# A change to a kernel

A Trainium2 kernel in Tile. Each change is traced through the code before it is run; then its result is given, and at the end why.

## The inputs

From the reference program:

~~~python
D_MODEL = 1024
BATCH = 1
SEQ = 512
DEPTH = 2
GRID_W = 64
CTX_LEN = 256
D_MIX = D_MODEL
N_MIXERS = 4
GROUP_W = D_MIX // N_MIXERS
N_PARTS = 10
D_IN = N_PARTS * GROUP_W
CONV_A_K = 31
DIFF_HEADS = 4
DIFF_DQK = GROUP_W // (2 * DIFF_HEADS)
DIFF_DV = 2 * DIFF_DQK
ROPE_HALF = DIFF_DQK // 2
ROPE_BASE = 10000.0
Q_BLOCK = 128
CHUNK = 128
SG_GROUPS = 4
SG_DIM = GROUP_W // SG_GROUPS
CONV_D_K = 3
D_FF = 4 * D_MODEL
EPS = 1e-6
kernel_name = 'hybrid_parallel_group_dit_block'
_drawn_inputs = setup_inputs
def setup_inputs(seed: int = 0) -> dict:
    key = jax.random.key(seed)
    ks = jax.random.split(key, 32)
    def nrm(k, shape, scale):
        return jax.random.normal(k, shape, jnp.float32) * scale
    def gain(k, shape):
        return 1.0 + nrm(k, shape, 0.05)
    return {
        'x': nrm(ks[0], (BATCH, SEQ, D_MODEL), 1.0),
        'c': nrm(ks[1], (BATCH, D_MODEL), 1.0),
        'ctx': nrm(ks[2], (BATCH, CTX_LEN, D_MODEL), 1.0),
        'c_ctx': nrm(ks[3], (D_MODEL,), 1.0),
        'ada_w': nrm(ks[4], (DEPTH, D_MODEL, 6 * D_MODEL), 0.5 * D_MODEL ** -0.5),
        'ada_b': nrm(ks[5], (DEPTH, 6 * D_MODEL), 0.01),
        'norm1_g': gain(ks[6], (DEPTH, D_MODEL)),
        'norm2_g': gain(ks[7], (DEPTH, D_MODEL)),
        'w_in': nrm(ks[8], (DEPTH, D_MODEL, D_IN), D_MODEL ** -0.5),
        'conv_a_w': nrm(ks[9], (DEPTH, CONV_A_K, GROUP_W), CONV_A_K ** -0.5),
        'conv_a_b': nrm(ks[10], (DEPTH, GROUP_W), 0.01),
        'ln_a_g': gain(ks[11], (DEPTH, GROUP_W)),
        'ln_a_b': nrm(ks[12], (DEPTH, GROUP_W), 0.01),
        'lam_q1': nrm(ks[13], (DEPTH, DIFF_DQK), 0.1),
        'lam_k1': nrm(ks[14], (DEPTH, DIFF_DQK), 0.1),
        'lam_q2': nrm(ks[15], (DEPTH, DIFF_DQK), 0.1),
        'lam_k2': nrm(ks[16], (DEPTH, DIFF_DQK), 0.1),
        'subln_g': gain(ks[17], (DEPTH, DIFF_DV)),
        'sg_ln_g': gain(ks[18], (DEPTH, GROUP_W)),
        'sg_ln_b': nrm(ks[19], (DEPTH, GROUP_W), 0.01),
        'sg_w': nrm(ks[20], (DEPTH, SG_GROUPS, CHUNK, CHUNK), CHUNK ** -0.5),
        'sg_b': gain(ks[21], (DEPTH, SG_GROUPS, CHUNK)),
        'conv_d_w': nrm(ks[22], (DEPTH, CONV_D_K, GROUP_W), CONV_D_K ** -0.5),
        'w_out': nrm(ks[23], (DEPTH, D_MIX, D_MODEL), D_MIX ** -0.5),
        'mlp_w1': nrm(ks[24], (DEPTH, D_MODEL, D_FF), D_MODEL ** -0.5),
        'mlp_w2': nrm(ks[25], (DEPTH, D_FF, D_MODEL), D_FF ** -0.5),
        'final_g': gain(ks[26], (D_MODEL,)),
    }
def setup_inputs(seed=0):
    import zlib
    import numpy as np
    out = dict(_drawn_inputs(seed))
    spreads = {}
    factors = {'conv_a_b': 8.0,
     'ln_a_g': 7.343,
     'ln_a_b': 64.0,
     'lam_q1': 8.0,
     'lam_k1': 27.147,
     'lam_q2': 8.0,
     'lam_k2': 8.0,
     'subln_g': 7.619,
     'sg_ln_g': 8.0,
     'sg_ln_b': 64.0,
     'sg_b': 7.574,
     'norm2_g': 3.571}
    for name, (base, spread) in spreads.items():
        noise = np.random.default_rng([zlib.crc32(name.encode()), seed]).standard_normal(out[name].shape)
        drawn = base * np.exp(spread * noise) if base else spread * noise
        out[name] = __import__('jax').numpy.asarray(drawn.astype(out[name].dtype))
    for name, factor in factors.items():
        out[name] = (out[name] * factor).astype(out[name].dtype)
    return out
~~~

## The kernel

This version passes the check below. Parts that the changes do not touch are left out, as marked.

~~~python
import heapq
import math
from contextlib import ExitStack
import concourse.bass as bass
import concourse.tile as tile
from concourse import mybir
from concourse._compat import with_exitstack
F32 = mybir.dt.float32
F32R = mybir.dt.float32r
BF16 = mybir.dt.bfloat16
AF = mybir.ActivationFunctionType
ALU = mybir.AluOpType
AX = mybir.AxisListType
PSUM = bass.MemoryType.PSUM
D = 1024
NL = 512
NC = 256
NT = NL + NC
DEPTH = 2
EPS = 1e-6
NBUF = 45
NPAD = 5
PADW = 15 + NL + 15 + NC + 15
RESERVE = 2
POOL_TAPS = 12
N_ATT = 12
ADA_GAP = (6000.0, 6000.0, 6000.0)
X_PAD = 3
N_MORE = 4
SPILL = (4, 5, 6)
SAVE_GAP = 4000.0
POOL_K = (1, 3, 5, 7)
RES_MOD = 2
SLACK = 0.0
CTX_LAG = 1
START = (0, "x", 4, 5, 1, "w", "c", 6, 7, 2, 8, 9, 3, 10, 11)
ROW0 = ("vp", "vv", "vp", "vv", "vp", "vv", "vp", "vv")
N_WT = 3
N_RAW, N_ARAW = 2, 3
S_G1, S_G2, S_CAW, S_CAB, S_LAG, S_LAB, S_CDW, S_SUB, S_ADAB = 0, 8, 16, 78, 80, 82, 84, 90, 91
N_SMALL = 91 + 48
GELU_C = 0.044715
GELU_S = math.sqrt(2.0 / math.pi)
SQ_D = 32.0 ** -0.5
K_OUT = [0, 1, 4, 5, 6, 7, 2, 3]
PRIO = {
    "weight_split": 1, "pe_main": 50, "ada_row": 45, "ada_rest": 45,
    "conv_dve": 30, "conv_pool": 30, "conv_norm": 20,
    "ev_aval": 10, "ev_agate": 10, "ev_cg": 10, "ev_xin": 10, "ev_bg": 3, "ev_u": 12, "ev_sv": 12, "ev_v": 8, "ev_qk": 8,
    "attention": 9, "attn_sub": 9, "attn_unit": 8, "attn_pv": 7, "attn_norm": 6,
    "residual": 10, "residual_ap": 14, "split_y": 2, "norm_third": 4, "norm_split": 3, "on_pool": 3, "affine": 3,
    "ev_ff": 10, "two": 14, "final_norm": 3, "group": 1, "ada_start": 2, "ada_turn": 1, "startup": 20, "cond_bcast": 7,
}
HAM_NS, HAM_COLS = 10240 / 3, 3060
class Ev:
    def __init__(self):
        self.t = None
        self.waiting = []
class Plan:
    def __init__(self):
        self.now = 0.0
        self.heap = []
        self.seq = 0
        self.prio = {}
        self.cols = {}
        self.current = 0
        self.asked = {e: [] for e in ("pe", "dve", "act", "pool")}
        self.taken = {e: False for e in self.asked}
        self.serving = {e: False for e in self.asked}
        self.taken["dma"] = False
        self.clock = {"pe": 0.0, "dve": 0.0, "act": 0.0, "pool": 0.0, "dma": 1700.0}
    def spawn(self, gen, at=None, prio=None):
        if gen not in self.prio:
            self.prio[gen] = PRIO.get(gen.__name__, self.current) if prio is None else prio
        self.seq += 1
        heapq.heappush(self.heap, (self.now if at is None else at, self.seq, gen))
    def op(self, eng, ns, lat=70.0):
        t = max(self.now, self.clock[eng]) + ns
        self.clock[eng] = t
        self.taken[eng] = False
        return t + lat
    def pe(self, cols, ns):
        w = int(max(self.now, self.clock["pe"]) / HAM_NS)
        if self.cols.get(w - 1, 0) < HAM_COLS:
            ns *= 2
        self.cols[w] = self.cols.get(w, 0) + cols
        return self.op("pe", ns, 150)
    def turn(self, eng):
        q = self.asked[eng]
        if not q and not self.taken[eng] and self.clock[eng] <= self.now:
            self.taken[eng] = True
            return
        ev = Ev()
        self.seq += 1
        heapq.heappush(q, (self.current, self.seq, ev))
        if not self.serving[eng]:
            self.serving[eng] = True
            self.spawn(self.serve(eng), prio=0)
        yield ev
    def serve(self, eng):
        while self.asked[eng]:
            if self.clock[eng] > self.now:
                yield self.clock[eng]
                continue
            if not self.taken[eng]:
                self.taken[eng] = True
                self.fire(heapq.heappop(self.asked[eng])[2])
            yield self.now
        self.serving[eng] = False
    def fire(self, ev, t=None):
        ev.t = self.now if t is None else max(t, self.now)
        for g in ev.waiting:
            self.spawn(g, ev.t)
        ev.waiting = []
    def run(self):
        while self.heap:
            t, _, g = heapq.heappop(self.heap)
            self.now = max(self.now, t)
            self.current = self.prio[g]
            try:
# ... lines 121 to 125 left out
            if isinstance(r, Ev):
                if r.t is None:
                    r.waiting.append(g)
                else:
                    self.spawn(g, max(r.t, self.now))
            else:
                self.spawn(g, max(r, self.now))
class Res:
    def __init__(self, plan, n, reserve=0, name=""):
        self.plan, self.free, self.reserve, self.name = plan, n, reserve, name
        self.queue = []
    def get(self, n=1, long=False):
        ev = Ev()
        self.queue.append((n, long, ev))
        self.serve()
        return ev
    def serve(self):
        rest = []
        for n, long, ev in self.queue:
            if self.free - n >= (self.reserve if long is True else int(long)):
                self.free -= n
                self.plan.fire(ev)
            else:
                rest.append((n, long, ev))
        self.queue = rest
    def put(self, n=1, at=None):
        def g():
            yield self.plan.now if at is None else at
            self.free += n
            self.serve()
        self.plan.spawn(g())
@with_exitstack
def hybrid_dit_kernel(
# ... lines 159 to 161 left out
    ctxT: bass.AP,
    ccol: bass.AP,
    ada0: bass.AP,
    adaT: bass.AP,
    small: bass.AP,
    fing: bass.AP,
    sgc: bass.AP,
    lamp: bass.AP,
    rope: bass.AP,
    ident: bass.AP,
    w_in: bass.AP,
    wo1: bass.AP,
# ... lines 174 to 177 left out
):
    nc = tc.nc
    P = Plan()
    const = ctx.enter_context(tc.tile_pool(name="const", bufs=1))
    ring = ctx.enter_context(tc.tile_pool(name="ring", bufs=3))
    pool = ctx.enter_context(tc.tile_pool(name="pool", bufs=NBUF))
    tiny = ctx.enter_context(tc.tile_pool(name="tiny", bufs=3))
    psp = ctx.enter_context(tc.tile_pool(name="psp", bufs=2, space=PSUM))
    ps1 = ctx.enter_context(tc.tile_pool(name="ps1", bufs=1, space=PSUM))
# ... lines 187 to 192 left out
    r_ring = Res(P, 3, name="ring")
    r_acc = Res(P, 2, name="acc")
    r_s = Res(P, 2, name="s")
    r_T = Res(P, 1, name="T")
    r_pv = Res(P, 1, name="pv")
    def buf(shape, dt=F32, name="buf"):
        return pool.tile(shape, dt, tag="u", name=name)
    def pad(name, dt=F32):
        return pool.tile([128, PADW], dt, tag="pad", bufs=NPAD, name=name)
    def bits(ap):
        return ap.bitcast(F32)
    def width(ap):
        n = 1
        for d in ap.shape[1:]:
            n *= d
        return n
    def v_tt(out, in0, in1, op):
        yield from P.turn("dve")
        nc.vector.tensor_tensor(out=out, in0=in0, in1=in1, op=op)
        return P.op("dve", 68 + 1.042 * width(out))
    def v_stt(out, in0, s, in1, op0, op1):
        yield from P.turn("dve")
        nc.vector.scalar_tensor_tensor(out=out, in0=in0, scalar=s, in1=in1, op0=op0, op1=op1)
        return P.op("dve", 130 + 1.042 * width(out))
    def v_ts(out, in0, s1, s2, op0, op1=None, psum=False):
        yield from P.turn("dve")
        if op1 is None:
            nc.vector.tensor_scalar(out=out, in0=in0, scalar1=s1, scalar2=None, op0=op0)
        else:
            nc.vector.tensor_scalar(out=out, in0=in0, scalar1=s1, scalar2=s2, op0=op0, op1=op1)
        return P.op("dve", 68 + (1.042 if psum else 0.52) * width(out))
    def v_copy(out, in_):
        yield from P.turn("dve")
        nc.vector.tensor_copy(out, in_)
        return P.op("dve", 68 + 0.52 * width(out))
    def act(out, in_, func, bias=None, scale=1.0, accum=None):
        kw = {}
        ptr = 0
        if bias is not None:
            kw["bias"] = bias
            ptr += 1
        if not isinstance(scale, float):
            ptr += 1
        if accum is not None:
            kw["accum_out"] = accum
            ptr += 1
        yield from P.turn("act")
        nc.scalar.activation(out=out, in_=in_, func=func, scale=scale, **kw)
        return P.op("act", 70 + 0.834 * width(out) + 70 * ptr)
    def a_copy(out, in_):
        yield from P.turn("act")
        nc.scalar.copy(out, in_)
        return P.op("act", (95 if width(out) > 600 else 55) + 0.834 * width(out))
    def p_tt(out, in0, in1, op):
        yield from P.turn("pool")
        nc.gpsimd.tensor_tensor(out=out, in0=in0, in1=in1, op=op)
        return P.op("pool", 100 + 2.16 * width(out) if op != ALU.pow else 300 + 165 * width(out))
    def p_ts(out, in0, s1, s2, op0, op1):
        yield from P.turn("pool")
        nc.gpsimd.tensor_scalar(out=out, in0=in0, scalar1=s1, scalar2=s2, op0=op0, op1=op1)
        return P.op("pool", 100 + 1.1 * width(out))
    def mm(out, lhsT, rhs, start, stop, ns=None):
        yield from P.turn("pe")
        nc.tensor.matmul(out, lhsT, rhs, start=start, stop=stop)
        n = width(out)
        passes = 1 if lhsT.dtype == F32R else 4
        return P.pe(n * passes, ns or max(n, 120) * passes / 2.4 + 2.5)
    def dma(out, in_, eng=None):
        (eng or nc.sync).dma_start(out=out, in_=in_)
        return P.op("dma", max(width(out) * 1.43, 60), 2300)
    id_sb = const.tile([128, 128], F32, name="id_sb")
    few = const.tile([128, 9], F32, name="few")
    ones, halves, mhalf, mean_w = few[:, 0:2], few[:, 2:4], few[:, 4:8], few[:, 8:9]
    fin_sb = const.tile([128, 8], F32, name="fin_sb")
    sc = const.tile([128, 8, 2], F32, name="sc")
    cbt = [const.tile([128, D], F32, name=f"cbt{s}") for s in range(2)]
    sm = [const.tile([128, N_SMALL], F32, name=f"sm{l}") for l in range(DEPTH)]
    md = [const.tile([128, 2, 48], F32, name=f"md{l}") for l in range(DEPTH)]
    gain1 = [const.tile([128, 2, 8], F32, name=f"gain1_{l}") for l in range(DEPTH)]
    gain2 = [const.tile([128, 2, 8], F32, name=f"gain2_{l}") for l in range(DEPTH)]
    fl = [const.tile([128, 6], F32, name=f"fl{l}") for l in range(DEPTH)]
    neglam, subg, lah = ([f[:, a:b] for f in fl] for a, b in ((0, 1), (1, 2), (2, 6)))
    caw = [sm[l][:, S_CAW:S_CAW + 62] for l in range(DEPTH)]
    X = {}
    xev = {}
    dram = ctx.enter_context(tc.tile_pool(name="dram", bufs=1, space=bass.MemoryType.DRAM))
    ysave = dram.tile([128, 8, NT], F32, name="ysave")
    xsave = dram.tile([128, 8, NL], F32, name="xsave")
    qk_dram = {(l, p): dram.tile([2, 3, 128, NT], F32, name=f"qk{l}{p}") for l in range(DEPTH) for p in range(2)}
    ev_cb = Ev()
    xp = {"n": NPAD}
    def x_get(k):
        return r_pad.get() if k >= 8 - xp["n"] else r_buf.get(1, True)
    def x_tile(k):
        return pad(f"x{k}") if k >= 8 - xp["n"] else buf([128, NT], name=f"x{k}")
    def x_put(t=None):
        r_pad.put(xp["n"], t)
        r_buf.put(8 - xp["n"], t)
        xp["n"] = X_PAD
    def cond_bcast():
        for s in range(2):
            for half in range(2):
                yield r_acc.get()
                p_ = acc_tile("acc", "cb")
                for j in range(4):
                    t = yield from mm(p_[:, j * 128:(j + 1) * 128], sc[:, half * 4 + j, s:s + 1].to_broadcast([128, 128]), id_sb,
                           True, True)
                yield t
                t = yield from a_copy(cbt[s][:, half * 512:(half + 1) * 512], p_)
                r_acc.put(1, t)
        P.fire(ev_cb, t)
    k_ev = [Ev() for _ in range(8)]
    k_left = [2] * 8
    def k_ready(k, t):
        k_left[k] -= 1
        if not k_left[k]:
            P.fire(k_ev[k], t)
    def ada_start():
        for b in range(4):
            yield r_acc.get()
            pm = acc_tile("acc", "am")
            for k in range(8):
                while not a0_q:
                    yield a0_ev[0]
                raw, t, n = a0_q[0]
                yield t
                a0_q.pop(0)
                t = yield from mm(pm[0:2, 0:256], sc[:, k, :], raw, k == 0, k == 7)
                r_att.put(n, t)
            P.spawn(ada_turn(b, pm, t))
    a0_q = []
    a0_ev = [Ev()]
    a0_done = Ev()
    def start_load(xl):
        def scale(b):
            for k in range(0, 8, 3):
                n = min(3, 8 - k)
                yield r_att.get()
                raw = buf([128, n, 256], name="a0")
                t = dma(raw, ada0[b, :, k:k + n])
                for j in range(n):
                    a0_q.append((raw[:, j], t, int(j == n - 1)))
                ev, a0_ev[0] = a0_ev[0], Ev()
                P.fire(ev)
        def shift(k):
            yield r_araw.get()
            raw = ring.tile([128, D], F32, tag="raw", bufs=N_RAW + N_ARAW, name="raw")
            P.spawn(row_start(k, raw, dma(raw, adaT[0, k])))
        for what in START:
            if what == "x":
                for k in range(8):
                    P.fire(xl[0][k], dma(X[k][:, 0:NL], xT[:, k]))
            elif what == "c":
                for k in range(8):
                    P.fire(xl[1][k], dma(X[k][:, NL:NT], ctxT[:, k]))
            elif what == "w":
                P.spawn(weight_loader())
                yield P.now + 1.0
            elif what < 4:
                yield from scale(what)
            else:
                yield from shift(what - 4)
        P.fire(a0_done)
    def row_start(k, raw, t):
        yield t
        yield ev_cb
        yield from row_work(0, k, ROW0[k], raw)
        t = yield from v_tt(md[0][:, :, k:k + 1], md[0][:, :, k:k + 1],
                            sm[0][:, S_ADAB + k:S_ADAB + k + 1].unsqueeze(1).to_broadcast([128, 2, 1]), ALU.add)
        k_ready(k, t)
    def ada_turn(b, pm, t):
        yield t
        yield r_buf.get()
        m2 = buf([2, 256], name="m2")
        t = yield from a_copy(m2, pm[0:2, 0:256])
        r_acc.put(1, t)
        yield t
        yield r_T.get()
        tp = acc_tile("T", "mt")
        for j in range(2):
            t = yield from mm(tp[:, 2 * j:2 * j + 2], m2[:, j * 128:(j + 1) * 128], id_sb[0:2, 0:2], True, True)
        r_buf.put(1, t)
        yield t
        v = tp[:, 0:4].rearrange("p (j s) -> p s j", j=2)
        r = 8 + 2 * b
        t = yield from v_tt(md[0][:, :, r:r + 2], v,
                 sm[0][:, S_ADAB + r:S_ADAB + r + 2].unsqueeze(1).to_broadcast([128, 2, 2]), ALU.add)
        r_T.put(1, t)
        t = yield from v_stt(gain1[0][:, :, 2 * b:2 * b + 2], md[0][:, :, r:r + 2], 1.0,
                  sm[0][:, S_G1 + 2 * b:S_G1 + 2 * b + 2].unsqueeze(1).to_broadcast([128, 2, 2]), ALU.add, ALU.mult)
        for j in range(2):
            k_ready(2 * b + j, t)
    nc.vector.memset(mhalf, -0.5)
    nc.scalar.activation(out=ones, in_=mhalf[:, 0:2], func=AF.Tanh)
    nc.scalar.dma_start(out=sc, in_=ccol)
    nc.scalar.dma_start(out=id_sb, in_=ident)
    for l in range(DEPTH):
        nc.scalar.dma_start(out=sm[l], in_=small[l])
    nc.scalar.dma_start(out=fin_sb, in_=fing)
    nc.vector.memset(ones, 1.0)
    nc.vector.memset(mean_w, 1.0 / 256.0)
    nc.vector.memset(halves, 0.0)
    nc.vector.memset(halves[0:64, 0:1], 1.0)
    nc.vector.memset(halves[64:128, 1:2], 1.0)
    def ada_row(l, r, engs, done):
        yield ev_cb
        yield r_araw.get()
        raw = ring.tile([128, D], F32, tag="raw", bufs=N_RAW + N_ARAW, name="raw")
        yield dma(raw, adaT[l, r])
        P.fire(done, (yield from row_work(l, r, engs, raw)))
    def row_work(l, r, engs, raw):
        yield r_buf.get()
        dump = buf([128, D], BF16, name="dump")
        t1 = P.now
        for s, e in enumerate(engs):
            if e == "v":
                yield from P.turn("dve")
                nc.vector.tensor_tensor_reduce(
                    out=dump, in0=raw, in1=cbt[s], op0=ALU.mult, op1=ALU.add, scale=1.0, scalar=0.0,
                    accum_out=md[l][:, s, r:r + 1])
                t = P.op("dve", 1140, 160)
                t1 = max(t1, t)
                yield t
            else:
                t = yield from p_tt(raw, raw, cbt[s], ALU.mult)
                yield t
                t = yield from act(raw, raw, AF.Copy, accum=md[l][:, s, r:r + 1])
                t1 = max(t1, t)
                yield t
        r_araw.put(1, t1)
        r_buf.put(1, t1)
        return t1
    def ada_fin(l, a, b, streams):
        for s in streams:
            yield from v_tt(md[l][:, s, a:b], md[l][:, s, a:b], sm[l][:, S_ADAB + a:S_ADAB + b], ALU.add)
            for p, g, dst in ((1, S_G1, gain1), (4, S_G2, gain2)):
                lo, hi = max(a, 8 * p), min(b, 8 * p + 8)
                if lo < hi:
                    yield from v_stt(dst[l][:, s, lo - 8 * p:hi - 8 * p], md[l][:, s, lo:hi], 1.0,
                          sm[l][:, g + lo - 8 * p:g + hi - 8 * p], ALU.add, ALU.mult)
        return P.clock["dve"] + 70
    def layer_consts(l, lam_sb):
        lam_init = 0.8 - 0.6 * math.exp(-0.3 * l)
        pr = lam_sb[:, DEPTH + l, 0:2]
        yield from v_tt(pr, lam_sb[:, l, 0:4:2], lam_sb[:, l, 1:4:2], ALU.mult)
        sm2 = tiny.tile([128, 2], F32, tag="lsm", bufs=1, name="lsm")
        yield from P.turn("dve")
        nc.vector.tensor_reduce(out=sm2, in_=pr, axis=AX.X, op=ALU.add)
        P.op("dve", 140)
        ex = tiny.tile([128, 2], F32, tag="lex", bufs=1, name="lex")
        yield from act(ex, sm2, AF.Exp)
        yield from v_tt(neglam[l], ex[:, 1:2], ex[:, 0:1], ALU.subtract)
        yield from v_ts(neglam[l], neglam[l], -lam_init, None, ALU.add)
        yield from v_ts(caw[l], sm[l][:, S_CAW:S_CAW + 62], 0.5, None, ALU.mult)
        yield from v_ts(lah[l], sm[l][:, S_LAG:S_LAG + 4], 0.5, None, ALU.mult)
        yield from v_ts(subg[l], sm[l][:, S_SUB:S_SUB + 1], 1.0 - lam_init, None, ALU.mult)
    order = []
    wev = []
    wt_ = {}
    def weight_loader():
        for i in range(len(order)):
            yield r_raw.get()
            raw = ring.tile([128, D], F32, tag="raw", bufs=N_RAW + N_ARAW, name="raw")
            t = dma(raw, order[i])
            P.spawn(weight_split(i, raw, t))
            while i - state["split"] > 1:
                yield state["split_ev"]
            if i == 1:
                yield a0_done
    state = {"split": -1, "split_ev": Ev()}
    split_turn = {}
    def weight_split(i, raw, t):
# ... lines 465 to 468 left out
        wh = ring.tile([128, 8, 128], F32R, tag="wh", name="wh")
        whf = wh.rearrange("p k m -> p (k m)")
        wl = ring.tile([128, 8, 128], F32R, tag="wl", name="wl")
# ... lines 472 to 481 left out
    def chunk():
        i = nxt["i"]
        nxt["i"] += 1
        return i
    def mm3(out, wh, wl, ah, al, start, stop):
        yield from mm(out, wh, ah, start, False)
        yield from mm(out, wh, al, False, False)
        return (yield from mm(out, wl, ah, False, stop))
    class Act:
        def __init__(self):
            self.hi = self.lo = self.made = None
            self.ev = [Ev(), Ev(), Ev()]
        def make(self, name):
            self.hi = buf([128, NT], F32R, name=name + "h")
            self.lo = buf([128, NT], F32R, name=name + "l")
    def thirds(t0, n):
        return range(t0 // 256, (t0 + n) // 256)
    def proj(p_, off, units, acts, t0, n):
        for k, ((wh, wl, j), a) in enumerate(zip(units, acts)):
            for s in thirds(t0, n):
                if a.ev[s].t is None or a.ev[s].t > P.now:
                    yield a.ev[s]
            t = yield from mm3(p_[:, t0 - off:t0 - off + n], wh[:, j], wl[:, j], a.hi[:, t0:t0 + n], a.lo[:, t0:t0 + n],
                    k == 0, k == len(units) - 1)
        return t
    def pair(cs, acts, spans, done):
        ps = []
        for c in cs:
            yield wev[c]
            yield r_s.get()
            ps.append(acc_tile("s", "pair"))
        for t0, n in spans:
            ts = [0.0, 0.0]
# ... lines 515 to 526 left out
    def units_of(i):
        wh, wl = wt_[i]
        return [(wh, wl, j) for j in range(8)]
    def acc_tile(kind, name="acc"):
        if kind == "s":
            return psp.tile([128, 1024], F32, tag="s", name=name)
        if kind == "acc":
            return psp.tile([128, 512], F32, tag="acc", name=name)
        return ps1.tile([128, 512], F32, tag=kind, name=name)
    r_ps = {"s": r_s, "acc": r_acc, "T": r_T, "pv": r_pv}
    def token_rstd(st, nb, scale):
        v = tiny.tile([128, 4], F32, tag="rs", name="rs")
        t = yield from v_ts(v[:, 0:nb], st, scale, EPS, ALU.mult, ALU.add, True)
        yield t
        r = tiny.tile([128, 4], F32, tag="rr", name="rr")
        t = yield from p_tt(r[:, 0:nb], v[:, 0:nb], mhalf[:, 0:nb], ALU.pow)
        yield t
        return r
    def rms_bcast(a, n, scale, kind):
        nb = n // 128
        yield r_T.get()
        st = acc_tile("T", "st")
        for b in range(nb):
            t = yield from mm(st[:, b:b + 1], a[:, b * 128:(b + 1) * 128], ones[:, 0:1], True, True)
        yield t
        r = yield from token_rstd(st[:, 0:nb], nb, scale)
        r_T.put(1)
        yield r_ps[kind].get()
        rb = acc_tile(kind, "rb")
        for b in range(nb):
            t = yield from mm(rb[:, b * 128:(b + 1) * 128], r[:, b:b + 1].to_broadcast([128, 128]), id_sb, True, True)
        yield t
        return rb
    def sum_squares(src, evs, n, eng):
        a = None
        for k, ev in enumerate(evs):
            yield ev
            yield r_buf.get()
            sq = buf([128, n], name="sq")
            t = yield from act(sq, src(k), AF.Square)
            yield t
            if a is None:
                a = sq
            else:
                t = yield from (v_tt if eng == "v" else p_tt)(a, a, sq, ALU.add)
                r_buf.put(1, t)
        yield t
        return a
    def norm_tiles(h, ss, t0, n, s, gain, shift, mod_ev, kind, pool_k=()):
# ... lines 576 to 581 left out
        def tile_done(t):
            left[0] -= 1
            if not left[0]:
                r_buf.put(1, t)
        def make(k):
            if h[k].made is None:
                h[k].made = Ev()
                yield r_buf.get(2, 12)
                h[k].make("h")
                P.fire(h[k].made)
            yield h[k].made
        def on_dve():
            for k in range(8):
                if k not in pool_k:
                    yield mod_ev[k]
                    yield from make(k)
                    yield r_buf.get()
                    u = buf([128, n], name="nu")
                    t = yield from v_stt(u, X[k][:, t0:t0 + n], gain[:, s, k:k + 1], a, ALU.mult, ALU.mult)
                    tile_done(t)
                    P.spawn(norm_split(h[k], u, t0, n, shift[:, s, k:k + 1], t))
                    yield t
        def on_pool():
            for k in pool_k:
                yield mod_ev[k]
                yield from make(k)
                yield r_buf.get()
                u = buf([128, n], name="nu")
                t = yield from p_tt(u, X[k][:, t0:t0 + n], a, ALU.mult)
                tile_done(t)
                P.spawn(affine(k, u, t))
                yield t
        def affine(k, u, t):
            yield t
            t = yield from act(u, u, AF.Identity, bias=shift[:, s, k:k + 1], scale=gain[:, s, k:k + 1])
            yield t
            yield from split(h[k], t0, n, u)
            r_buf.put(1)
        if pool_k:
            P.spawn(on_pool())
        yield from on_dve()
    def norm_split(hk, u, t0, n, sh, t):
        yield t
        t = yield from act(hk.hi[:, t0:t0 + n], u, AF.Identity, bias=sh)
        yield t
        t = yield from v_stt(hk.lo[:, t0:t0 + n], u, sh, bits(hk.hi[:, t0:t0 + n]), ALU.add, ALU.subtract)
        r_buf.put(1, t)
        for q in thirds(t0, n):
            P.fire(hk.ev[q], t)
    def split(a, t0, n, src):
        t = yield from a_copy(a.hi[:, t0:t0 + n], src)
        yield t
        t = yield from v_tt(a.lo[:, t0:t0 + n], src, bits(a.hi[:, t0:t0 + n]), ALU.subtract)
        for q in thirds(t0, n):
            P.fire(a.ev[q], t)
        yield t
    def gelu2(z, n):
        yield r_buf.get()
        sq = buf([128, n], name="gsq")
        t = yield from act(sq, z, AF.Square)
        yield t
        t = yield from v_stt(sq, sq, 1.0 / GELU_C, z, ALU.add, ALU.mult)
        yield t
        t = yield from act(sq, sq, AF.Tanh, scale=GELU_S * GELU_C)
        yield t
        t = yield from v_stt(z, sq, 1.0, z, ALU.add, ALU.mult)
        r_buf.put(1, t)
        yield t
    W_ORDER = [("cm", 0, 0), ("cm", 1, 0), ("cm", 0, 1), ("cm", 1, 1), ("tm", 6, 0), ("cm", 5, 0), ("cm", 5, 1),
               ("tm", 4, 0), ("cm", 2, 0), ("cm", 3, 0), ("cm", 8, 0), ("cm", 9, 0), ("cm", 7, 0),
               ("cm", 8, 1), ("cm", 9, 1), ("cm", 2, 1), ("cm", 3, 1), ("cm", 7, 1)]
    for l in range(DEPTH):
        for kind, part, hf in W_ORDER:
            order.append(w_in[l, part * 2 + hf])
# ... lines 656 to 666 left out
    wev.extend(Ev() for _ in order)
    def free_ring(i):
        wt_.pop(i)
        r_ring.put(1, P.clock["pe"])
    class Layer:
        pass
    def mixers(L):
# ... lines 674 to 696 left out
        alc = {(p, hf): Ev() for p in range(10) for hf in range(2)}
        def ev_aval(hf, p_, t0, n, put=r_acc.put):
            t = yield from a_copy(z[0, hf][:, t0:t0 + n], p_[:, 0:n])
            put(1, t)
            yield t
        def ev_agate(hf, p_, t0, n, put=r_acc.put):
            if t0 == 0:
                yield r_pad.get()
# ... lines 705 to 732 left out
        def conv_dve(hf):
# ... lines 734 to 737 left out
            for j in range(31 - POOL_TAPS):
                w_ = caw[l][:, hf * 31 + j:hf * 31 + j + 1]
                if j == 0:
                    t = yield from v_ts(ca[:, 0:wd], gp[:, 0:wd], w_, sm[l][:, S_CAB + hf:S_CAB + hf + 1], ALU.mult, ALU.add)
                else:
                    t = yield from v_stt(ca[:, 0:wd], gp[:, j:j + wd], w_, ca[:, 0:wd], ALU.mult, ALU.add)
# ... lines 744 to 773 left out
        def conv_norm():
# ... lines 775 to 780 left out
            for t0, n, o in src:
                yield r_pv.get()
                mp = acc_tile("pv", "mean")
                for i in range(2):
                    t = yield from mm(mp[:, 0:n], mean_w.to_broadcast([128, 128]), L.cy[i][:, o:o + n], i == 0, i == 1)
                yield t
                for i in range(2):
# ... lines 788 to 862 left out
        def stacks(pair):
            src = [qk_dram[l, pair][i].bitcast(F32R) for i in range(2)]
            for hs in range(4):
                yield r_buf.get(2)
                st = [buf([96, NT], F32R, name=nm) for nm in ("qs", "ks")]
                for i, w in enumerate((full, NT)):
                    yield from P.turn("pool")
                    nc.gpsimd.dma_start(out=st[i][:, 0:w], in_=src[i][:, 32 * hs:32 * hs + 32, 0:w])
                    t = P.op("pool", 1030, 2900)
                L.stk[pair][hs] = st
                if hs % 2:
                    P.fire(L.stk_ev[pair, hs // 2], t)
        def ev_v(bp, blks, p_):
            if bp == 0:
                yield r_buf.get(2, True)
                L.v = [buf([128, 3, 256], name=f"v{i}") for i in range(2)]
            for i in range(2):
                b = blks[bp + i]
                t = yield from a_copy(L.v[b // 3][:, b % 3], p_[:, i * 256:(i + 1) * 256])
                P.fire(L.v_ev[b], t)
            r_acc.put(1, t)
            yield t
        r_e = Res(P, 3, name="e")
        r_wt = Res(P, N_WT, name="wt")
        def attn_sub(pair, hh, sub, qt, k0, kn, e, su, done):
# ... lines 888 to 895 left out
            mx = tiny.tile([128, 2], F32, tag="mx", name="mx")
# ... lines 897 to 904 left out
        def attn_unit(pair, hh, qt, k0, kn, wt, qi, done):
# ... lines 906 to 908 left out
            su = tiny.tile([128, 4], F32, tag="su", bufs=5, name="su")
# ... lines 910 to 976 left out
        def more_units():
            yield L.w_done
            yield r_buf.get(N_MORE, True)
            r_att.put(N_MORE)
            r_e.put(N_MORE // 2)
            P.fire(L.more_ev)
        def stack_free(done):
            for ev in done:
                yield ev
            r_buf.put(8)
# ... lines 987 to 1036 left out
        def ev_cg(hf, p_, t0, n):
            t = yield from a_copy(z[8, hf][:, t0:t0 + n], p_[:, 0:n])
            r_acc.put(1, t)
            yield t
        def ev_xin(hf, p_, t0, n):
            dx, dc = z[8, hf], L.yf[6 + hf]
            t1 = t0 + n
            t = yield from v_tt(dx[:, t0:t1], p_[:, 0:n], dx[:, t0:t1], ALU.mult)
            r_acc.put(1, t)
            yield t
            w_ = [sm[l][:, S_CDW + hf * 3 + j:S_CDW + hf * 3 + j + 1] for j in range(3)]
            yield from v_ts(dc[:, t0:t1], dx[:, t0:t1], w_[1], None, ALU.mult)
            t = yield from v_stt(dc[:, t0 + 1:t1], dx[:, t0:t1 - 1], w_[0], dc[:, t0 + 1:t1], ALU.mult, ALU.add)
# ... lines 1050 to 1055 left out
        def ev_bg(hf, p_, t0, n):
            yield z["d_ev", hf]
            u = L.yf[6 + hf][:, t0:t0 + n]
            t = yield from v_tt(u, p_[:, 0:n], u, ALU.mult)
            r_acc.put(1, t)
            if t0 + n == full:
                P.fire(L.yf_ev[6 + hf], t)
        def sg_load():
            yield r_buf.get(2, True)
            L.sg = [buf([128, 512], name="sgln"), buf([128, 768], name="sgw")]
            dma(L.sg[0], sgc[l, :, 0:512])
            L.sg_t = dma(L.sg[1], sgc[l, :, 512:1280])
            yield r_buf.get(2, True)
            L.sv = [buf([128, 3, 256], name=f"sv{i}") for i in range(2)]
        def ev_sv(bp, blks, p_):
            yield r_buf.get()
            zc = buf([128, 512], name="zsv")
            t = yield from a_copy(zc, p_[:, 0:512])
            r_acc.put(1, t)
            yield t
            yield from gelu2(zc, 512)
            st = tiny.tile([128, 2, 6], F32, tag="bst", name="bst")
            mv = tiny.tile([128, 2, 2], F32, tag="bmv", name="bmv")
            for i in range(2):
                yield from P.turn("dve")
                nc.vector.bn_stats(out=st[:, i], in_=zc[:, i * 256:(i + 1) * 256])
                P.op("dve", 335)
                yield from P.turn("dve")
                nc.vector.bn_aggr(out=mv[:, i], in_=st[:, i])
                t = P.op("dve", 80)
            yield t
            r = yield from token_rstd(mv[:, :, 1], 2, 0.25)
            t = yield from v_ts(r[:, 0:2], r[:, 0:2], 0.5, None, ALU.mult)
            yield max(t, L.sg_t)
            for i in range(2):
                b = blks[bp + i]
# ... lines 1092 to 1098 left out
        def ev_u(hf, p_, t0, n):
            zu = L.yf[4 + hf][:, t0:t0 + n]
            t = yield from a_copy(zu, p_[:, 0:n])
            r_acc.put(1, t)
            yield t
            yield from gelu2(zu, n)
# ... lines 1105 to 1107 left out
            yield r_s.get()
            sp = acc_tile("s", "sp")
            for b in bs:
                for gi in range(2):
                    g = hf * 2 + gi
                    t = yield from mm(sp[gi * 64:(gi + 1) * 64, b * 128 - t0:(b + 1) * 128 - t0],
                           L.sv[b // 3][:, b % 3, g * 64:(g + 1) * 64], L.sg[1][:, g * 128:(g + 1) * 128], True, True)
            yield t
# ... lines 1116 to 1130 left out
        def before(part, hf):
            if part == 0:
                yield r_buf.get(1, True)
                z[0, hf] = buf([128, NT], name="aval")
            elif part == 8:
                yield r_buf.get(1, True)
                z[8, hf] = buf([128, NT], name="cg")
            elif part == 9:
                yield r_buf.get(1, True)
                L.yf[6 + hf] = buf([128, NT], name="yd")
                z["d_ev", hf] = Ev()
            elif part == 5:
                yield r_buf.get(1, True)
                L.yf[4 + hf] = buf([128, NT], name="yu")
        def first_two():
            cs = [chunk(), chunk()]
            ps = []
            for part in range(2):
                yield from before(part, 0)
                yield r_s.get()
                ps.append(acc_tile("s", "w"))
            for c in cs:
                yield wev[c]
# ... lines 1154 to 1178 left out
        for kind, part, hf in steps:
# ... lines 1180 to 1182 left out
            if kind == "tm":
# ... lines 1184 to 1190 left out
                for bp in range(0, len(blks), 2):
                    yield r_acc.get()
                    p_ = acc_tile("acc", "tm")
                    for i in range(2):
                        b = blks[bp + i]
                        for k in range(8):
# ... lines 1197 to 1203 left out
                            o_ = p_[:, i * 256:(i + 1) * 256]
                            yield from mm(o_, ah, wh, k == 0, False)
                            yield from mm(o_, ah, wl, False, False)
                            t = yield from mm(o_, al, wh, False, k == 7)
                    P.spawn((ev_v if part == 4 else ev_sv)(bp, blks, p_), t)
                for c in ci:
# ... lines 1210 to 1216 left out
            for t0, n in ([(0, NL), (NL, NC)] if part == 3 else segs):
                yield r_acc.get()
                p_ = acc_tile("acc", "w")
                t = yield from proj(p_, t0, units_of(c), h, t0, n)
                fn = {0: ev_aval, 1: ev_agate, 8: ev_cg, 9: ev_xin, 7: ev_bg, 5: ev_u}.get(part)
# ... lines 1222 to 1225 left out
    def split_y(L, k):
# ... lines 1227 to 1229 left out
        if k in SPILL:
            t = dma(ysave[:, k, 0:full], L.yf[k][:, 0:full])
            r_buf.put(1, t)
            yield t
# ... lines 1234 to 1237 left out
            raw = buf([128, full], name="yr")
            yield dma(raw, ysave[:, k, 0:full])
            yield from split(a, 0, full, raw)
            r_buf.put(1)
        elif k < 2:
            yield r_pad.get()
            a.hi = pad("yh", F32R)
# ... lines 1245 to 1254 left out
    def residual(L, p_, off, m, t0, n, part, kind, ev=None):
        s = 1 if t0 >= NL else 0
        yield xev[m]
        yield L.gate_ev[part]
        t = yield from v_stt(X[m][:, t0:t0 + n], p_[:, t0 - off:t0 - off + n], md[L.l][:, s, part * 8 + m:part * 8 + m + 1],
                  X[m][:, t0:t0 + n], ALU.mult, ALU.add)
        if kind:
            r_ps[kind].put(1, t)
        if ev is not None:
            P.fire(ev, t)
        yield t
    def residual_ap(L, p_, off, m, t0, n, part):
        s = 1 if t0 >= NL else 0
        yield L.gate_ev[part]
        yield r_buf.get()
        d = buf([128, n], name="res")
        t = yield from act(d, p_[:, t0 - off:t0 - off + n], AF.Copy, scale=md[L.l][:, s, part * 8 + m:part * 8 + m + 1])
        r_acc.put(1, t)
        yield t
        yield xev[m]
        t = yield from p_tt(X[m][:, t0:t0 + n], X[m][:, t0:t0 + n], d, ALU.add)
        r_buf.put(1, t)
        yield t
    def reload_x(L):
        last = L.last
        for k in range(8):
            if k == 8 - X_PAD:
                for i in range(2):
                    yield L.y[i].ev[0]
            yield x_get(k)
            X[k] = x_tile(k)
            t = dma(X[k][:, 0:NL], xsave[:, k] if last else xT[:, k])
            if not last:
                t = dma(X[k][:, NL:NT], ctxT[:, k])
            P.fire(xev[k], t)
    def save_x(L):
        for a in L.h:
            for ev in a.ev:
                yield ev
        pads = xp["n"]
        xp["n"] = X_PAD
        for k in range(8):
            t = dma(xsave[:, k], X[k][:, 0:NL])
            (r_pad if k >= 8 - pads else r_buf).put(1, t)
            yield P.now + SAVE_GAP
    def out_proj(L):
# ... lines 1301 to 1305 left out
        for m in range(8):
# ... lines 1307 to 1317 left out
            for t0, n in L.segs:
                yield r_acc.get()
                p_ = acc_tile("acc", "wo")
                t = yield from proj(p_, t0, us, [L.y[k] for k in K_OUT[0:6]], t0, n)
                if m % RES_MOD:
                    P.spawn(residual_ap(L, p_, t0, m, t0, n, 2), t)
                else:
                    P.spawn(residual(L, p_, t0, m, t0, n, 2, "acc"), t)
            for c in held:
                free_ring(c)
# ... lines 1328 to 1333 left out
        for s in range(2 if L.last else 3):
# ... lines 1335 to 1337 left out
            for m in range(8):
                yield r_s.get()
                p_ = acc_tile("s", "wo")
                wh, wl = wt_[cs[m // 4]]
                us = [(wh, wl, (m % 4) * 2 + j) for j in range(2)]
# ... lines 1343 to 1347 left out
    def norm_third(L, h, xe, s, gain, shift, mod_ev):
        ss = sum_squares(lambda k: X[k][:, 256 * s:256 * s + 256], [xe[k, s] for k in range(8)], 256, "p")
        yield from norm_tiles(h, ss, 256 * s, 256, 1 if s == 2 else 0, gain, shift, [mod_ev] * 8, "acc", POOL_K)
    def ev_ff(L, f, p_, off, t0, n, kind):
        yield r_buf.get()
        rl = buf([128, n], name="rl")
# ... lines 1354 to 1364 left out
    def mlp(L, nxt_layer):
# ... lines 1366 to 1368 left out
        for g in range(4):
            ff = [Act() for _ in range(8)]
            i = 0
            while i < 8:
                if g == 0 and i == 0:
# ... lines 1374 to 1376 left out
                    yield from pair([chunk(), chunk()], L.h2, [(256 * s, 256) for s in range(ns)],
                                    lambda j, p_, t0, n, kind: ev_ff(L, ff[j], p_, 0, t0, n, kind))
                    i = 2
                    continue
# ... lines 1381 to 1384 left out
                yield r_s.get()
                p_ = acc_tile("s", "w1")
                for t0, n in L.segs:
                    t = yield from proj(p_, 0, units_of(c), L.h2, t0, n)
                P.spawn(ev_ff(L, ff[i], p_, 0, 0, full, "s"), t)
                free_ring(c)
                i += 1
            if g == 3:
                r_buf.put(16, P.clock["pe"])
                L.x3 = {(m, s): Ev() for m in range(8) for s in range(3)}
                for s in range(ns):
# ... lines 1396 to 1399 left out
                    else:
                        P.spawn(final_norm(L, s))
            m = 0
            while m < 8:
                if g == 3 and m == 6:
                    cs = [chunk(), chunk()]
                    for s in range(ns):
                        for j, c in enumerate(cs):
                            if s == 0:
                                yield wev[c]
                            yield r_s.get()
                            p_ = acc_tile("s", "w2")
                            t = yield from proj(p_, 256 * s, units_of(c), ff, 256 * s, 256)
                            P.spawn(residual(L, p_, 256 * s, 6 + j, 256 * s, 256, 5, "s", L.x3[6 + j, s]), t)
                            if s == ns - 1:
                                free_ring(c)
                    break
                c = chunk()
                yield wev[c]
                yield r_s.get()
                p_ = acc_tile("s", "w2")
                for t0, n in L.segs:
                    t = yield from proj(p_, 0, units_of(c), ff, t0, n)
                def two(p_=p_, m=m, g=g):
                    for i, (t0, n) in enumerate(L.segs):
                        lastseg = i == len(L.segs) - 1
                        yield from residual(L, p_, 0, m, t0, n, 5, "s" if lastseg else None)
                        if g == 3:
                            for q in thirds(t0, n):
                                P.fire(L.x3[m, q])
                P.spawn(two(), t)
                free_ring(c)
                m += 1
            r_buf.put(16, P.clock["pe"])
    def final_norm(L, s):
        ss = sum_squares(lambda k: X[k][:, 256 * s:256 * s + 256], [L.x3[k, s] for k in range(8)], 256, "p")
        a = yield from ss
        rb = yield from rms_bcast(a, 256, 1.0 / D, "acc")
        r_buf.put(1)
        for k in range(8):
            yield r_buf.get()
            o_ = buf([128, 256], name="fo")
            t = yield from v_stt(o_, X[k][:, 256 * s:256 * s + 256], fin_sb[:, k:k + 1], rb[:, 0:256], ALU.mult, ALU.mult)
            yield t
            nc.sync.dma_start(out=outT[:, k, 256 * s:256 * s + 256], in_=o_)
            t = P.op("dma", 400, 2000)
            r_buf.put(1, t)
    layers = []
    for l in range(DEPTH):
        L = Layer()
        L.l, L.last = l, l == DEPTH - 1
        L.mod1_ev, L.mod2_ev = Ev(), Ev()
        L.gate_ev = {2: Ev(), 5: Ev()}
        L.h = [Act() for _ in range(8)]
        L.h2 = [Act() for _ in range(8)]
        layers.append(L)
    def startup():
        L = layers[0]
        yield r_buf.get(8 - NPAD + 16)
        yield r_pad.get(NPAD)
        for a in L.h:
            a.make("h")
            a.made = Ev()
            P.fire(a.made)
        xl = [[Ev() for _ in range(8)] for _ in range(2)]
        th = tiny.tile([128, 8, 2], F32, tag="cth", bufs=1, name="cth")
        yield from act(th, sc, AF.Tanh, scale=0.5)
        yield from v_ts(th, th, 0.5, 0.5, ALU.mult, ALU.add)
        t = yield from v_tt(sc, sc, th, ALU.mult)
        for k in range(8):
            X[k] = x_tile(k)
        P.spawn(start_load(xl))
        P.spawn(cond_bcast())
        yield t
        P.spawn(ada_start())
        yield 6000.0
        def group(t0, n, s):
            ss = sum_squares(lambda k: X[k][:, t0:t0 + n], xl[s], n, "v")
            yield from norm_tiles(L.h, ss, t0, n, s, gain1[0], md[0][:, :, 0:8], k_ev, "pv")
            done[s] = True
            if len(done) == 2:
                x_put()
        done = {}
        P.spawn(group(0, NL, 0))
        P.spawn(group(NL, NC, 1))
        yield r_buf.get()
        lam_sb = buf([128, 2 * DEPTH, 4, 32], name="lam")
        yield dma(lam_sb[:, 0:DEPTH], lamp)
        for l in range(DEPTH):
            yield from layer_consts(l, lam_sb)
        r_buf.put(1, P.clock["dve"])
    def ada_rest():
        L0, L1 = layers
        yield L0.h[7].ev[0]
        def rows(l, parts, engs, gap, streams):
            ds = []
            for part in parts:
                for k in range(8):
                    d = Ev()
                    ds.append(d)
                    P.spawn(ada_row(l, part * 8 + k, engs, d))
                    yield P.now + gap
            for d in ds:
                yield d
        yield from rows(0, (2,), "vp", ADA_GAP[0], (0, 1))
        t = yield from ada_fin(0, 16, 24, (0, 1))
        P.fire(L0.gate_ev[2], t)
        yield from rows(0, (3, 4), "vp", ADA_GAP[1], (0, 1))
        t = yield from ada_fin(0, 24, 40, (0, 1))
        P.fire(L0.mod2_ev, t)
        yield from rows(0, (5,), "vp", ADA_GAP[2], (0, 1))
        t = yield from ada_fin(0, 40, 48, (0, 1))
        P.fire(L0.gate_ev[5], t)
        yield L0.h2[0].ev[2]
        yield from rows(1, (0, 1), "vv", 9000.0, (0, 1))
        t = yield from ada_fin(1, 0, 16, (0, 1))
        P.fire(L1.mod1_ev, t)
        yield from rows(1, (2, 3, 4, 5), "v", 6000.0, (0,))
        t = yield from ada_fin(1, 16, 48, (0,))
        P.fire(L1.mod2_ev, t)
        for part in (2, 5):
            P.fire(L1.gate_ev[part], t)
    finished = []
    def pe_main():
        for i, L in enumerate(layers):
            yield from mixers(L)
            yield from out_proj(L)
            yield from mlp(L, layers[i + 1] if i + 1 < DEPTH else None)
        finished.append(1)
    L0 = layers[0]
    P.spawn(startup())
    P.spawn(pe_main(), 1.0)
    P.spawn(ada_rest(), 1.0)
    P.run()
    assert finished, (nxt, [(r.name, r.free, [(q[0], q[1]) for q in r.queue]) for r in
                            (r_buf, r_raw, r_ring, r_acc, r_s, r_T, r_pv)])
def _host(inputs):
    import numpy as np
    f = lambda n: np.asarray(inputs[n])
    L = DEPTH
# ... lines 1540 to 1542 left out
    out["ctxT"] = f("ctx")[0].T.reshape(8, 128, NC).transpose(1, 0, 2)
    out["ccol"] = np.stack([f("c")[0], f("c_ctx")]).reshape(2, 8, 128).transpose(2, 1, 0)
    a0 = f("ada_w")[0, :, D:2 * D].reshape(8, 128, 4, 256).transpose(2, 1, 0, 3)
    out["ada0"] = np.ascontiguousarray(a0)
    out["adaT"] = f("ada_w").transpose(0, 2, 1).reshape(L, 48, 128, D)
    sub = np.concatenate([f("subln_g"), f("subln_g")], axis=1)[:, :, None]
    taps = lambda a, n: a.transpose(0, 2, 1).reshape(L, 2, 128, n).transpose(0, 2, 1, 3).reshape(L, 128, 2 * n)
    out["small"] = np.concatenate(
        [col(f("norm1_g")), col(f("norm2_g")), taps(f("conv_a_w"), 31), col(f("conv_a_b")), col(f("ln_a_g")),
         col(f("ln_a_b")), taps(f("conv_d_w"), 3), sub, col(f("ada_b"))], axis=2)
    out["fing"] = f("final_g").reshape(8, 128).T
    bc = lambda a: np.broadcast_to(a[:, None, :], (L, 128, a.shape[-1]))
    sgw = f("sg_w").transpose(0, 3, 1, 2).reshape(L, 128, 512)
# ... lines 1556 to 1567 left out
    out["rope"] = np.stack([np.cos(ang), sign * np.sin(ang)], axis=1).astype(np.float32)
    out["ident"] = np.eye(128, dtype=np.float32)
    wi = f("w_in").reshape(L, 8, 128, 10, 2, 128).transpose(0, 3, 4, 2, 1, 5).reshape(L, 10, 2, 128, D)
    wt = f("w_in").reshape(L, 2, 4, 128, 10, 256).transpose(0, 4, 1, 3, 2, 5).reshape(L, 10, 2, 128, D)
# ... lines 1572 to 1579 left out
def kernel(**inputs):
# ... lines 1581 to 1586 left out
    for name, a in arrays.items():
        args[name] = nc.dram_tensor(name, a.shape, mybir.dt.from_np(a.dtype), kind="ExternalInput").ap()
    args["outT"] = nc.dram_tensor("outT", (128, 8, NL), F32, kind="ExternalOutput").ap()
# ... lines 1590 to 1595 left out
~~~

## The check

Each version is built for the chip and then run in the instruction-level simulator with its race detector on. The run must end, and the outputs must be finite and agree with the reference within bounds. A version can fail by a data race, a semaphore race, a deadlock, NaN or inf, wrong values, a read of memory that it has not written, or a refusal by the build. The simulator fills memory that was never written with NaN and refuses most reads of bytes that still belong to an earlier tile. Tile gives a tile its slot at its first write; tiles of one tag take their slots in the order in which the code first writes them, while other ready work may be reordered; a deadlock over slots is found when the kernel is built.

## Change 1, to the kernel above

~~~diff
--- before.py
+++ after.py
@@ -33,8 +33,9 @@
 RES_MOD = 2
 SLACK = 0.0
 CTX_LAG = 1
-START = (0, "x", 4, 5, 1, "w", "c", 6, 7, 2, 8, 9, 3, 10, 11)
-ROW0 = ("vp", "vv", "vp", "vv", "vp", "vv", "vp", "vv")
+WARM = 3
+START = (0, "p", "x", 4, 5, 1, "w", "c", 6, 7, 2, 8, 9, 3, 10, 11, "q")
+ROW0 = ("vp",) * 8
 N_WT = 3
 N_RAW, N_ARAW = 2, 3
 S_G1, S_G2, S_CAW, S_CAB, S_LAG, S_LAB, S_CDW, S_SUB, S_ADAB = 0, 8, 16, 78, 80, 82, 84, 90, 91
@@ -49,7 +50,7 @@
     "ev_aval": 10, "ev_agate": 10, "ev_cg": 10, "ev_xin": 10, "ev_bg": 3, "ev_u": 12, "ev_sv": 12, "ev_v": 8, "ev_qk": 8,
     "attention": 9, "attn_sub": 9, "attn_unit": 8, "attn_pv": 7, "attn_norm": 6,
     "residual": 10, "residual_ap": 14, "split_y": 2, "norm_third": 4, "norm_split": 3, "on_pool": 3, "affine": 3,
-    "ev_ff": 10, "two": 14, "final_norm": 3, "group": 1, "ada_start": 2, "ada_turn": 1, "startup": 20, "cond_bcast": 7,
+    "ev_ff": 10, "two": 14, "final_norm": 3, "group": 1, "ada_start": 2, "ada_turn": 1, "startup": 20, "cond_bcast": 7, "row_start": 5, "on_dve": 4,
 }
 HAM_NS, HAM_COLS = 10240 / 3, 3060
 class Ev:
@@ -339,7 +340,12 @@
             raw = ring.tile([128, D], F32, tag="raw", bufs=N_RAW + N_ARAW, name="raw")
             P.spawn(row_start(k, raw, dma(raw, adaT[0, k])))
         for what in START:
-            if what == "x":
+            if what == "p":
+                dma(sm[0], small[0])
+            elif what == "q":
+                dma(sm[1], small[1])
+                dma(fin_sb, fing)
+            elif what == "x":
                 for k in range(8):
                     P.fire(xl[0][k], dma(X[k][:, 0:NL], xT[:, k]))
             elif what == "c":
@@ -384,11 +390,9 @@
             k_ready(2 * b + j, t)
     nc.vector.memset(mhalf, -0.5)
     nc.scalar.activation(out=ones, in_=mhalf[:, 0:2], func=AF.Tanh)
-    nc.scalar.dma_start(out=sc, in_=ccol)
-    nc.scalar.dma_start(out=id_sb, in_=ident)
-    for l in range(DEPTH):
-        nc.scalar.dma_start(out=sm[l], in_=small[l])
-    nc.scalar.dma_start(out=fin_sb, in_=fing)
+    sc_t = dma(sc, ccol)
+    id_t = dma(id_sb, ident)
+    nc.vector.memset(cbt[0][:, 0:512], 0.0)
     nc.vector.memset(ones, 1.0)
     nc.vector.memset(mean_w, 1.0 / 256.0)
     nc.vector.memset(halves, 0.0)
@@ -1455,23 +1459,26 @@
         layers.append(L)
     def startup():
         L = layers[0]
+        xl = [[Ev() for _ in range(8)] for _ in range(2)]
         yield r_buf.get(8 - NPAD + 16)
         yield r_pad.get(NPAD)
+        for k in range(8):
+            X[k] = x_tile(k)
+        P.spawn(start_load(xl))
         for a in L.h:
             a.make("h")
             a.made = Ev()
             P.fire(a.made)
-        xl = [[Ev() for _ in range(8)] for _ in range(2)]
+        for i in range(WARM):
+            yield r_acc.get()
+            r_acc.put(1, (yield from mm(acc_tile("acc", "warm"), cbt[0][:, 0:128], cbt[0][:, 0:512], True, True)))
+        yield sc_t
         th = tiny.tile([128, 8, 2], F32, tag="cth", bufs=1, name="cth")
         yield from act(th, sc, AF.Tanh, scale=0.5)
         yield from v_ts(th, th, 0.5, 0.5, ALU.mult, ALU.add)
         t = yield from v_tt(sc, sc, th, ALU.mult)
-        for k in range(8):
-            X[k] = x_tile(k)
-        P.spawn(start_load(xl))
-        P.spawn(cond_bcast())
-        yield t
-        P.spawn(ada_start())
+        P.spawn(ada_start(), t)
+        P.spawn(cond_bcast(), max(t, id_t))
         yield 6000.0
         def group(t0, n, s):
             ss = sum_squares(lambda k: X[k][:, t0:t0 + n], xl[s], n, "v")
~~~

### Trace

1. The diff, hunk by hunk.
 - Constants: `WARM = 3` is new; `START` gains "p" second and "q" last; `ROW0` becomes eight "vp".
 - `PRIO`: adds "row_start" 5 and "on_dve" 4.
 - `start_load`: "p" loads `sm[0]`; "q" loads `sm[1]` and `fin_sb`, through `dma`, whose default queue is `nc.sync`.
 - Prologue: five loads on the scalar queue go; `sc` and `id_sb` load through `dma`, giving `sc_t` and `id_t`; `cbt[0][:, 0:512]` is zeroed by VectorE.
 - `startup`: X tiles and `start_load` move ahead of `a.make`; three warm-up matmuls into tag "acc" read `cbt[0]`; spawns of `ada_start` and `cond_bcast` are timed.

2. The `START` dispatch. Does "p" or "q" reach `elif what < 4`, where a string against an int would raise? The chain tests "p", "q", "x", "c", "w" in turn, and only integers fall through. Integer 0 equals none of the strings and calls `scale(0)`. The dispatch holds.

3. Who writes `sm[0]` before its first read in program order? Tile orders a read after a write only when the write is traced first, so a read traced earlier would find unwritten memory. Readers: `row_start` (S_ADAB, k 0 to 7), `ada_turn` (S_ADAB, S_G1), `layer_consts` for l=0 (S_LAG, S_CAW, S_SUB), later `ada_fin` (S_ADAB, S_G2) and the conv code. "p" is second in `START`, after `scale(0)`. `scale(0)` takes three `r_att` units for k = 0, 3, 6. `r_att` is built in left-out lines; with N_ATT = 12 as its evident size, three pass at once. `yield r_att.get()` on a fired event respawns at the present time, so "p" is traced at nearly the same plan time as the spawn. `ada_turn` needs 8 matmuls and waits on `t` of the a0 loads, thousands of ns later. `sm[0]` is written before its readers.

4. Who writes `sm[1]` before its first read? `layer_consts(1, lam_sb)` reads `sm[1][:, S_CAW:S_CAW + 62]` through `v_ts(caw[l], ...)`, and `caw[l]` is that same slice: it halves in place. It also reads S_LAG and S_SUB. These run in `startup`, after `yield 6000.0`, then `yield r_buf.get()`, then `yield dma(lam_sb...)`. "q" is traced only after all of `START`, including `shift(7)`. So the question is when the plan reaches "q" compared with when it reaches `layer_consts(1)`.

5. The time of "q". `shift(k)` does `yield r_araw.get()`; the release is in `row_work`, `r_araw.put(1, t1)`. With N_ARAW = 3, eight shifts need five releases: the fourth shift (START 7, k=3) waits for the first row to finish. START numbers 4, 5, 6, 7, 8, 9, 10, 11 are k = 0 to 7. The last, k=7, waits for row 4. Rows wait on `ev_cb`, fired after four `cond_bcast` rounds, and on the raw load. Each row at "vp" costs 1140 on VectorE and, on Pool, 100 + 2.16·1024 = 2312.

6. The plan's DMA clock bounds it too. `dma` costs max(1.43·width, 60). Through the items in order: `sc` 60, `id_sb` 183, scale(0) 8·256·1.43 = 2929, "p" 199, x 8·732 = 5857, two raws 2·1464 = 2929, scale(1) 2929, two weights about 2929, c 8·366 = 2929, then 6, 7, scale(2), 8, 9, scale(3), 10, 11: six raws 8786 and 5857. From 1700 that ends near 37,000 ns. But the clock advances when `dma` is called, not when plan time passes; in `start_load`, apart from the `yield P.now + 1.0` at "w", only resource waits move plan time. The waits of step 5 are what delay "q".

7. The time of `layer_consts(1)`. `yield 6000.0` is an absolute time. `lam_sb` is then loaded by `dma`, behind whatever has been queued already: at 6000 ns the calls made include scale(0), "p", x, 4, 5, scale(1), perhaps "w", "c", 6, since these need no release (three araw units: k=0,1,2). The clock stands at about 1700 + 60 + 183 + 2929 + 199 + 5857 + 2929 + 2929 + 2929 + 2929 + 1464 = 24,108. Then `lamp`, width 2·4·32 = 256, 366 ns, plus 2300: ready near 26,800 ns. So `layer_consts` begins near 26,800 at priority 20, on VectorE with row and norm work ahead of it.

8. When do rows release? k=0 and k=1 raws land after x: near 1700+243+2929+199+5857+1464 = 12,392, plus 2300 = 14,700, and 16,200; k=2 lands near 26,400. Row 0 runs from 14,700, frees at about 14,700 + 2312 (Pool) + the ScalarE pass 70 + 854 + 70: near 18,200. Then 7 (k=3) is issued at 18,200 with the DMA clock already at about 24,100, landing near 27,900. Row 1 frees near 20,500, after which scale(2) follows if `r_att` allows, then 8 (k=4). Next, 9 (k=5) needs row 2, whose data lands at 26,400: freed near 29,900. 10 (k=6) needs row 3, landed near 27,900: freed near 32,000 as Pool serialises. 11 (k=7) needs row 4, which landed after scale(2)'s 2929 and its own 1464: near 32,000, freed near 35,500. "q" is therefore traced no earlier than about 35,000 ns.

9. Does `layer_consts(1)` come before that? From 26,800 it runs `layer_consts(0)`: some eight short operations, each about 70 to 140 ns, and one ScalarE Exp, without waits on completion between them except queue turns. Layer 1 adds the same. Priority 20 puts it behind `group`, `row_start` (5) and `on_dve` (4) on VectorE. Group 0's `on_dve` tiles of 512 columns (about 660 ns each) wait on `mod_ev[k]`, the k_ready of rows and of `ada_turn`, so VectorE is far from full: the rows arrive one per about 2300 ns. About sixteen VectorE turns, some of them queued behind a 1140 ns operation, would finish near the mark: 16·(up to 600 average) = 9600, so `caw[1]` could be reached between about 30,000 and 37,000. The queue is close to idle between rows, which favours the early end.

10. Consequence if early: `v_ts(caw[1], sm[1]...)` would be traced with no prior write to `sm[1]`. The const tile has no earlier writer, so this is a read of unwritten memory, refused or NaN; the later `dma` would then overwrite the halved taps besides. No event links "q" to `layer_consts`: `startup` yields only `dma(lam_sb...)`, and `a0_done` is not waited on there.

11. The other places. The warm-up reads `cbt[0][:, 0:512]` zeroed by the memset at trace start; F32 operands, output [128, 512] one bank, start and stop true: legal. `cond_bcast` later overwrites `cbt[0]`, ordered by Tile as a write after a read. `r_acc` has 2 units, released at each matmul's time; no shortage. The `ones` activation reads `mhalf` after its memset. `sc` and `id_sb` loads are traced before any read. `ROW0` "vp" writes `md[0][:, 1, k]` by ScalarE's accumulator; in `row_work` the Pool multiply writes `raw` after VectorE's read, ordered by Tile. X tiles before `a.make` take the same counted units.

12. Weighing. The one unordered pair is the `sm[1]` load in "q" against `layer_consts(1)`; plan times put the read ahead of the load by several thousand ns, though left-out sizes (`r_att`, `weight_split`) leave some doubt. The forecast is a read of memory never written, in `caw[1]`.

Verdict before the run: it reads memory that it has not written, or goes out of bounds (chance of passing: 30 in 100).

### Result

The version read memory that it had not written, or went out of bounds.

~~~text
RuntimeError: Attempt to read data for sbuf tensor sm1_82 (id: 13) accessed memory that's uninitialized
~~~

## Trying a fix

Steps 4 and 10 found it: `sm1_82` is `sm[1]`, which `layer_consts(1, lam_sb)` reads before "q" loads it. The load must be traced first. Issuing it in `startup`, ahead of the `lamp` load, fixes that order without a wait; `fin_sb` can stay in "q".

~~~diff
--- before.py
+++ after.py
@@ -344,5 +344,4 @@
                 dma(sm[0], small[0])
             elif what == "q":
-                dma(sm[1], small[1])
                 dma(fin_sb, fing)
             elif what == "x":
@@ -1492,4 +1491,5 @@
         yield r_buf.get()
         lam_sb = buf([128, 2 * DEPTH, 4, 32], name="lam")
+        dma(sm[1], small[1])
         yield dma(lam_sb[:, 0:DEPTH], lamp)
         for l in range(DEPTH):
~~~

The same generator now traces the load of `sm[1]` and then every read in `layer_consts(1)`, so Tile orders them and the halved taps are not overwritten. `fin_sb` is first read by the last `final_norm`, far behind "q". No buffer or wait is added; the plan's DMA clock moves by 199 ns at an earlier point. A second fault hidden in the new startup order is the main risk, and looks small. Chance of passing: 88 in 100.

The patched version passed the check.

The patched version passes, which confirms that `sm[1]` must be loaded before `layer_consts(1, lam_sb)` is traced; it was not run on a chip. The patch cures the fault. It gives up part of the deferral: this load now precedes the `lamp` load, and only `fin_sb` stays in "q". The forecast's "first read by the last `final_norm`" is false: the first `final_norm` traced reads it. No further place needs mending in the printed lines.

## Why change 1 failed

The deciding rule is trace order, which rests on the code and the runs: a read traced before the only write has no write to wait for. Before the change the prologue loop `nc.scalar.dma_start(out=sm[l], in_=small[l])` ran ahead of every generator.

A chip would be harmed too (not run): the halving in `caw[1]` would work on whatever SBUF held, and the later load would then leave the taps not halved. `lah[1]` and `subg[1]` would be computed from whatever SBUF held wherever their reads, too, are traced before the load.

The trace in hindsight. Steps 4, 5 and 10 decided it.

- Step 8: row 0 "near 18,200" leaves out VectorE's 1140 + 160, which `yield t` puts before Pool. It frees near 19,400, and row 1 near 21,700, not "20,500". `scale(2)` does not wait for row 1: in `START` it follows 7, which row 0 releases; only 8 needs row 1.
- Step 8: k=3 "landing near 27,900" drops the `lamp` load of step 7; it is about 28,200. Row 2 frees near 31,200, not "29,900". Row 3 frees near 33,500, not "32,000". Row 4 lands near 32,600 and frees near 37,400, not "35,500".
- Step 9: "about sixteen VectorE turns" is 14; `caw[1]` is the twelfth.
- Step 9: "`on_dve` (4)" is not its priority here. `norm_tiles` runs it by `yield from on_dve()`, not by a spawn, so it keeps `group`'s 1; `startup` at 20 is behind it either way.
- Step 12: "by several thousand ns" did not follow from step 9's range up to 37,000, which passed 35,500.

Steps 3 and 8 rested on the left-out size of `r_att`. The result settles the order left open in step 9.

To carry over. When a load moves from straight-line setup into a generator that waits on resources, check that the load is still traced before every read of that tile. An event fired after the load is emitted and waited on by the reading generator before its reads, a reader spawned only after the load is emitted, or a load emitted by the reading generator ahead of its reads, makes that certain; without such a link it rests on the plan's times, and a wait on a different load does not by itself ensure it.
